# A change to a kernel

A Trainium2 kernel in Tile. Each change is traced through the code before it is run; then its result is given, and at the end why.

## The inputs

From the reference program:

~~~python
D_MODEL = 1024
BATCH = 1
SEQ = 256
DEPTH = 2
N_EVEN = (DEPTH + 1) // 2
N_ODD = DEPTH // 2
D_PLE = 256
EPS = 1e-6
CONV_GROUPS = 8
CONV_GROUP_DIM = 64
CONV_DIM = CONV_GROUPS * CONV_GROUP_DIM
CONV_WIDTH = 3
GMLP_HEADS = 8
GMLP_HEAD_DIM = 64
GMLP_DIM = GMLP_HEADS * GMLP_HEAD_DIM
GMLP_CHUNK = 128
EVEN_IN = 3 * CONV_DIM + 2 * GMLP_DIM
EVEN_MIX = CONV_DIM + GMLP_DIM
MLA_HEADS = 8
MLA_NOPE = 64
MLA_ROPE = 32
MLA_V = 64
MLA_QK = MLA_NOPE + MLA_ROPE
Q_LORA = 384
KV_LORA = 256
ROPE_THETA = 10000.0
ATTN_BLOCK = 128
MLSTM_HEADS = 4
MLSTM_QK = 64
MLSTM_V = 128
MLSTM_CHUNK = 64
ODD_IN = Q_LORA + KV_LORA + MLA_ROPE + 2 * MLSTM_HEADS * MLSTM_QK + 2 * MLSTM_HEADS * MLSTM_V + 2 * MLSTM_HEADS
ODD_MIX = MLA_HEADS * MLA_V + MLSTM_HEADS * MLSTM_V
D_FF = -(-8 * D_MODEL // (3 * 256)) * 256
DEPTH_2 = 1
N_MIXERS = 4
CONV_WIDTH_2 = 31
HGRN_EXPAND = 128
HGRN_HEADS = D_MODEL // HGRN_EXPAND
HGRN_CHUNK = 64
POOL_WINDOWS = (2, 4, 8, 16)
SB_HEADS = 16
def setup_inputs(seed=0):
    out = dict(first_inputs(seed))
    for name, value in second_inputs(seed + 1).items():
        if name != "x":
            out[name + "_2"] = value
    return out
def setup_inputs(seed=0):
    import zlib
    import numpy as np
    out = dict(_drawn_inputs(seed))
    spreads = {}
    factors = {'g_ple': 4.353,
     'ev_g_v': 3.758,
     'od_g_qa': 8.0,
     'od_g_kva': 8.0,
     'od_g_q': 8.0,
     'od_g_k': 8.0,
     'od_g_mh': 4.839,
     'ada_b_2': 5.266,
     'norm_mix_g_2': 8.0,
     'norm_ffn_g_2': 5.127,
     'conv_b_in_2': 8.0,
     'conv_b_dw_2': 8.0,
     'conv_ln_g_2': 8.0,
     'conv_ln_b_2': 8.0,
     'moe_b_rg_2': 8.0,
     'moe_b_re_2': 22.256}
    for name, (base, spread) in spreads.items():
        noise = np.random.default_rng([zlib.crc32(name.encode()), seed]).standard_normal(out[name].shape)
        drawn = base * np.exp(spread * noise) if base else spread * noise
        out[name] = __import__('jax').numpy.asarray(drawn.astype(out[name].dtype))
    for name, factor in factors.items():
        out[name] = (out[name] * factor).astype(out[name].dtype)
    return out
~~~

## The kernel

This version passes the check below. Parts that the changes do not touch are left out, as marked.

~~~python
import math
from contextlib import ExitStack
import concourse.bass as bass
import concourse.tile as tile
from concourse import mybir
from concourse._compat import with_exitstack
F32 = mybir.dt.float32
F32R = mybir.dt.float32r
BF16 = mybir.dt.bfloat16
I32 = mybir.dt.int32
AF = mybir.ActivationFunctionType
ALU = mybir.AluOpType
# ... lines 13 to 15 left out
D = 1024
# ... lines 17 to 19 left out
NEXP = 32
# ... lines 21 to 28 left out
def kernel_body(ctx, tc, A, out, stop=None):
    nc = tc.nc
    V, S, T, G, SP = nc.vector, nc.scalar, nc.tensor, nc.gpsimd, nc.sync
    ctx.enter_context(tc.manual_schedule())
    RING, SPLIT, EARLY, NEXT, WRING = SLOT_PLAN
    SLOTS = RING + SPLIT + EARLY + NEXT + WRING
    const = ctx.enter_context(tc.tile_pool(name="const", bufs=1))
    stats = ctx.enter_context(tc.tile_pool(name="stats", bufs=2))
    xp = ctx.enter_context(tc.tile_pool(name="xp", bufs=1))
    ring = ctx.enter_context(tc.tile_pool(name="ring", bufs=RING))
# ... lines 39 to 47 left out
    def act(o, i, f, scale=1.0, bias=0.0, accum_out=None):
        if accum_out is None:
            return S.activation(o, i, f, bias=bias, scale=scale)
        return S.activation(o, i, f, bias=bias, scale=scale, accum_out=accum_out)
    def tt(o, a, b, op, e=None):
        return (e or V).tensor_tensor(o, a, b, op=op)
    def ts(o, a, s1, s2, op0, op1=None, e=None):
        if op1 is None:
            return (e or V).tensor_scalar(o, a, s1, None, op0=op0)
        return (e or V).tensor_scalar(o, a, s1, s2, op0=op0, op1=op1)
    def stt(o, a, s, b, op0, op1, accum_out=None):
        if accum_out is None:
            return V.scalar_tensor_tensor(o, a, s, b, op0=op0, op1=op1)
        return V.scalar_tensor_tensor(o, a, s, b, op0=op0, op1=op1, accum_out=accum_out)
    def red(o, i, op):
        return V.tensor_reduce(o, i, op=op, axis=AX.X)
    MUL, ADD, SUB, MAX, MIN = ALU.mult, ALU.add, ALU.subtract, ALU.max, ALU.min
# ... lines 65 to 84 left out
        T.matmul(o, lhsT, rhs, start=start, stop=stop_)
# ... lines 86 to 94 left out
    def warm(n):
        if n:
            pt = psum("aux")
            for _ in range(n):
                T.matmul(pt, ones_b, ones_b[:, 0:1].to_broadcast([128, 512]), start=True, stop=True)
# ... lines 100 to 121 left out
    def prep(pieces=1, ahead=RING):
# ... lines 123 to 126 left out
        if k0 == 0:
            while len(raws) < min(i + ahead, len(seq)):
                load(pieces)
            if i in EARLY_AT:
                preload(1 + EARLY_AT.index(i))
# ... lines 132 to 140 left out
        act(hi[:, :f], src, AF.Copy)
# ... lines 142 to 157 left out
    X = xp.tile([128, 2, D], F32, name="X")
# ... lines 159 to 162 left out
    V.memset(ones_b, 1.0)
    ident = const.tile([128, 128], F32, name="ident")
    G.memset(ident, 1.0)
    G.affine_select(out=ident, in_=ident, pattern=[[1, 128]], compare_op=ALU.is_equal, fill=0.0,
                    base=0, channel_multiplier=-1)
    mhalf = const.tile([128, 8], F32, name="mhalf")
    G.memset(mhalf, -0.5)
# ... lines 170 to 172 left out
    G.memset(upper, 1.0)
    G.affine_select(out=upper, in_=upper, pattern=[[1, 128]], compare_op=ALU.is_ge, fill=0.0,
                    base=0, channel_multiplier=-1)
    supper_b = dconst.tile([128, 128], BF16, name="supper_b")
    G.memset(supper_b, 1.0)
    G.affine_select(out=supper_b, in_=supper_b, pattern=[[1, 128]], compare_op=ALU.is_gt, fill=0.0,
                    base=0, channel_multiplier=-1)
    ones = const.tile([128, 128], F32, name="ones")
    G.memset(ones, 1.0)
# ... lines 182 to 196 left out
    def t512(name, pool, bufs=2):
        return pool.tile([128, 512], F32, name=name, tag=name, bufs=bufs)
    x0T = {}
    for h in range(2):
        for g in range(2):
            x0T[h, g] = t512("cs" if h == 0 else "bs", l0).rearrange("p (k t) -> p k t", k=4)
# ... lines 203 to 205 left out
    def power(o, i, n):
        G.tensor_tensor(o, i, mhalf[:, :n], op=ALU.pow)
    def norm_stat(h, want_half=False, e=None):
        ss = stats.tile([128, 2], F32, name="ss", tag=f"ss{h}")
        pt = psum("aux")
        for c in range(2):
            act(pt, X[:, h, c * 512:(c + 1) * 512], AF.Square, scale=D ** -0.5,
                accum_out=ss[:, c:c + 1])
        ms = stats.tile([128, 1], F32, name="ms", tag=f"ms{h}")
        if e is None:
            stt(ms, ss[:, 0:1], EPS, ss[:, 1:2], ADD, ADD)
        else:
            tt(ms, ss[:, 0:1], ss[:, 1:2], ADD, e=e)
# ... lines 219 to 221 left out
        if want_half:
            tt(rs[:, 1:2], rs[:, 0:1], mhalf[:, 0:1], MUL, e=G)
        rstd[h] = rs
    def affine(dst, src, g, sc, bi=None):
        for i in range(4):
            k = 4 * g + i
            act(dst[:, i, :], src[:, i, :], AF.Identity, scale=sc[:, k:k + 1],
                bias=0.0 if bi is None else bi[:, k:k + 1])
    def x_split(h, g, gcol, src, bi=None):
        xf = small.tile([128, 4, 128], F32, name="xf", tag="xf")
        affine(xf, src, g, vc[:, gcol:gcol + 8] if isinstance(gcol, int) else gcol, bi)
        sl = slice(4 * g, 4 * g + 4)
        V.tensor_copy(xTh[:, h, sl, :], xf)
        tt(xTl[:, h, sl, :], xf, xTh[:, h, sl, :].bitcast(F32), SUB)
# ... lines 236 to 241 left out
    def diag_rstd(h):
        dg = small.tile([128, 128], F32, name="dg", tag=f"dg{h}", bufs=1)
        ts(dg, ident, rstd[h][:, 0:1], None, MUL, e=G)
# ... lines 245 to 256 left out
    def half_chunk(pt, n, h, blocks, x_of=xw, k0s=(0, 4), nks=(4, 4), first=True, last=True):
        for bi, w in enumerate(blocks):
            for kk in range(nks[bi]):
                hi, lo = w(kk)
                mm3(pt[:, :n], x_of(h, k0s[bi] + kk), (hi[:, :n], lo[:, :n]),
                    first and bi == 0 and kk == 0,
                    last and bi == len(blocks) - 1 and kk == nks[bi] - 1)
    def dense(n, evac, by_half=False):
# ... lines 265 to 274 left out
        for bi in range(2):
            b = nxt()
            for h in range(2):
                half_chunk(pts[h], n, h, [b], k0s=(4 * bi,), first=bi == 0, last=bi == 1)
                if bi == 1:
                    evac(h, pts[h][:, :n])
    def split_t(dst_hi, dst_lo, tp):
        act(dst_hi, tp, AF.Copy)
        tt(dst_lo, tp, dst_hi.bitcast(F32), SUB)
    def resid(h, n, pt):
        sl = X[:, h, n * 512:(n + 1) * 512]
        tt(sl, sl, pt, ADD)
    def x0_load(h, g):
        SP.dma_start(x0T[h, g], A["xT"][:, h, 4 * g:4 * g + 4, :])
    def x0_split(h, k):
        src, gk = x0T[h, k // 4][:, k % 4, :], vc[:, col["g_mix"] + k:col["g_mix"] + k + 1]
        act(xTh[:, h, k, :], src, AF.Copy, scale=gk)
        stt(xTl[:, h, k, :], src, gk, xTh[:, h, k, :].bitcast(F32), MUL, SUB)
    act(stats.tile([128, 1], F32, name="first", bufs=1), mhalf[:, 0:1], AF.Copy)
# ... lines 294 to 302 left out
    for k in range(4):
# ... lines 304 to 309 left out
        act(hi, src, AF.Copy)
# ... lines 311 to 330 left out
    def rope_tables():
        lp = mid
        posf = lp.tile([128, 2], F32, name="posf", bufs=1)
        V.tensor_copy(posf, pos_i)
        invf = lp.tile([128, 16], F32, name="invf", bufs=1)
        for j in range(16):
            V.memset(invf[:, j:j + 1], float(bass_f32(10000.0 ** (-2.0 * j / 32))))
# ... lines 338 to 340 left out
        for q, shift in enumerate((0.25, 0.0)):
# ... lines 342 to 353 left out
            for h in range(2):
                for w_, gn in enumerate((row("gq_pe"), row("gk_pe"))):
                    V_dst = rope[:, h, w_, q]
                    if q == 0:
                        tt(V_dst, gn.rearrange("p (a f) -> p a f", a=2),
                           kk[:, h:h + 1, :].to_broadcast([128, 2, 16]), MUL)
# ... lines 360 to 365 left out
    tt(wsT, wsT, upper[:, None, :].to_broadcast([128, 8, 128]), MUL, e=G)
    ada_pool, crow = [None], [None, False]
    def ada_load(q):
        while background and background[0][0] <= q - 3:
            background.pop(0)[1]()
        raw = ada_pool[0].tile([128, D], F32, name="ada", tag="ada", bufs=3)
# ... lines 372 to 377 left out
        ada_next.append((q, lambda: stt(raw, raw, 1.0, crow[0], MUL, MUL, accum_out=modc[:, q:q + 1])))
# ... lines 379 to 382 left out
    def ada_rows():
# ... lines 384 to 386 left out
        act(rows_, pt[0:48, 0:128], AF.Copy)
        G.dma_start(ada_row, rows_)
# ... lines 389 to 393 left out
    cs = [None, None]
# ... lines 395 to 397 left out
    V.memset(zcT[:, :, 0:2], 0.0)
    cv = mx.tile([128, 4, 256], F32, name="cv")
    def ev_v(h, pt):
        v_ = t512("gv", mx)
        act(v_, pt, AF.Gelu_apprx_tanh, scale=rstd[h][:, 0:1])
        sq = t512("sq", mx, 1)
        act(sq, v_, AF.Square)
        st = small.tile([128, 8], F32, name="st8", tag=f"st8{h}")
        red(st, sq.rearrange("p (a d) -> p a d", a=8), ADD)
# ... lines 407 to 411 left out
        fill(TG["v"][h], lambda: tt(v8, v8, r8[:, :, None].to_broadcast([128, 8, 64]), MUL))
    def ev_u(h, pt):
        u_ = t512("gu", mx)
        act(u_, pt, AF.Gelu_apprx_tanh, scale=rstd[h][:, 0:1])
        gu[h] = u_
    yb = [None, None]
    def spatial(h):
# ... lines 419 to 425 left out
        tt(m_.rearrange("p (a d) -> p a d", a=8), m_.rearrange("p (a d) -> p a d", a=8),
           vc[:, b0:b0 + 8][:, :, None].to_broadcast([128, 8, 64]), ADD)
# ... lines 428 to 430 left out
        t_ = psum("tp").rearrange("p (k t) -> p k t", k=4)
# ... lines 432 to 434 left out
    def ev_c(h, pt):
        cs[h] = t512("cs", mx)
        act(cs[h], pt, AF.Identity, scale=rstd[h][:, 0:1])
    def ev_x(h, pt):
        zc[h] = cs[h]
        stt(zc[h], pt, rstd[h][:, 0:1], cs[h], MUL, MUL)
        def tr():
# ... lines 442 to 444 left out
            act(zcT[:, :, 2 + 128 * h:130 + 128 * h], t_, AF.Copy)
# ... lines 446 to 453 left out
    def ev_b(h, pt):
        bs[h] = t512("bs", mx)
        act(bs[h], pt, AF.Identity, scale=rstd[h][:, 0:1])
        def tr():
# ... lines 458 to 462 left out
            act(yTh[:, h, 0:4, :], ya, AF.Copy)
# ... lines 464 to 476 left out
    def out_proj(korder, gcol, yw, want_half=False):
        pts = {}
        for n in range(2):
            b = nxt()
            for h in range(2):
                pts[n, h] = psum("mm")
                half_chunk(pts[n, h], 512, h, [b], x_of=yw, k0s=(korder[0],), nks=(4,), last=False)
        b2 = [nxt(True), nxt(True)]
        flush()
        for h in range(2):
            for n in range(2):
                half_chunk(pts[n, h], 512, h, [b2[n]], x_of=yw, k0s=(korder[1],), nks=(4,), first=False)
# ... lines 489 to 492 left out
    def ffn_ple(l, end, mid=None):
# ... lines 494 to 496 left out
        crow[:] = ap_.tile([128, D], F32, name="crow"), False
        G.dma_start(crow[0], row_bcast(A["c"], D))
# ... lines 499 to 502 left out
        at = {}
# ... lines 504 to 508 left out
        def ev_gate(h, pt):
            n = pt.shape[1]
            at[h] = t512("at", ap_, 3)
            act(at[h][:, :n], pt, AF.Silu, scale=rstd[h][:, 0:1])
# ... lines 513 to 535 left out
        for n in range(2):
            pts = [psum("mm"), psum("mm")]
            for bi in range(4):
                b = nxt()
                for h in range(2):
                    half_chunk(pts[h], 512, h, [b], x_of=aw, k0s=(DOWN_K[bi][0],), nks=(DOWN_K[bi][1],),
                               first=bi == 0, last=False)
            b2 = [nxt(True), nxt(True)]
            for h in range(2):
                half_chunk(pts[h], 512, h, b2, x_of=aw, k0s=(DOWN_K[4][0], DOWN_K[5][0]), nks=(4, 4),
                           first=False)
# ... lines 547 to 550 left out
        ppt = ap_.tile([128, 2, D], F32, name="pp", tag="aTl")
# ... lines 552 to 555 left out
        for n in range(2):
            for h in range(2):
# ... lines 558 to 561 left out
                act(pp[h][:, n * 512:(n + 1) * 512], pt, AF.Copy, scale=-0.5)
        hold.clear()
        flush()
        for n in range(2):
            def ev_ple(h, pt, n=n):
                tg = t512("at", ap_, 3)
                act(tg, pt, AF.Tanh, scale=rstd[h][:, 1:2])
                stt(tg, tg, -1.0, pp[h][:, n * 512:(n + 1) * 512], ADD, MUL)
                sl = X[:, h, n * 512:(n + 1) * 512]
                tt(sl, sl, tg, ADD)
                if n == 1:
                    end(h)
# ... lines 574 to 587 left out
    G.memset(cmask, 0.0)
    G.affine_select(out=cmask[:, 128:], in_=cmask[:, 128:], pattern=[[-1, 128]], compare_op=ALU.is_ge,
# ... lines 590 to 593 left out
    def mixer1():
# ... lines 595 to 598 left out
        G.dma_start(gmh, row_bcast(A["g_mh"], 512))
        def tile_of(tag, bufs):
            return lambda name, shape=(128, 512), dt=F32: mp.tile(list(shape), dt, name=name, tag=tag or name, bufs=bufs)
        own, lat, zt, sqt = tile_of(None, 1), tile_of("lat", 6), tile_of("zt", 4), tile_of("sq", 1)
# ... lines 603 to 615 left out
        def sumsq(o, i, n):
            act(sqt("sqj", (128, 512))[:, :n], i, AF.Square, accum_out=o)
        def lat_t(h, src, n, gcol, dh, dl):
# ... lines 619 to 622 left out
            for i in range(n):
                act(xf[:, i, :], t_[:, i, :], AF.Identity, scale=vc[:, gcol + i:gcol + i + 1])
            V.tensor_copy(dh, xf[:, :n, :])
            tt(dl, xf[:, :n, :], dh.bitcast(F32), SUB)
        def ev_a(h, pt):
            za[h] = zt(f"za{h}")
            act(za[h][:, :296], pt, AF.Identity, scale=rstd[h][:, 0:1])
# ... lines 630 to 636 left out
        def rope_apply(o, src, w_, h, nh):
            def b(q, i=None):
                t_ = rope[:, h, w_, q]
                if i is None:
                    return t_.rearrange("p a f -> p (a f)")[:, None, :].to_broadcast([128, nh, 32])
                return t_[:, i:i + 1, :].to_broadcast([128, nh, 16])
# ... lines 643 to 647 left out
        def ev_b(h, pt):
            ql[h] = zt(f"ql{h}")
            act(ql[h][:, :384], pt, AF.Identity, scale=rstd[h][:, 0:1])
# ... lines 651 to 664 left out
        def gates():
# ... lines 666 to 670 left out
            def log():
                act(af, af, AF.Exp, scale=-1.0)
# ... lines 673 to 678 left out
        def gates2(lf):
# ... lines 680 to 684 left out
            V.tensor_copy(F_, pt[:, 0:8].rearrange("p (h a) -> p h a", h=2))
# ... lines 686 to 688 left out
        def arow(h):
            t_ = psum("tp").rearrange("p (k t) -> p k t", k=4)
            for i in range(4):
                T.transpose(t_[:, i, :], mstat["a"][:, h, i:i + 1].to_broadcast([128, 128]), ident)
            cm = cmask[:, 128:256][:, None, :]
            if h == 0:
                W[0] = [own("w0a", (128, 2, 128)), own("w0b", (128, 2, 128))]
                W[1] = [own("w1a", (128, 2, 256)), own("w1b", (128, 2, 256))]
                for j in range(2):
                    tt(W[0][j], t_[:, 2 * j:2 * j + 2, :], cm.to_broadcast([128, 2, 128]), ADD)
                    V.tensor_copy(W[1][j][:, :, 0:128], t_[:, 2 * j:2 * j + 2, :])
            else:
                for j in range(2):
                    tt(W[1][j][:, :, 128:256], t_[:, 2 * j:2 * j + 2, :], cm.to_broadcast([128, 2, 128]), ADD)
# ... lines 703 to 709 left out
            act(em, em, AF.Exp, scale=-1.0)
# ... lines 711 to 714 left out
        def ev_c(h, pt):
            mqk[h] = zt(f"mqk{h}")
            act(mqk[h], pt, AF.Identity, scale=rstd[h][:, 0:1])
            def tr():
# ... lines 719 to 721 left out
                act(mT[:, :, h * 128:(h + 1) * 128], t_, AF.Copy)
            fill(TG["ct"][h], tr)
        def norm8(src, n, name):
            sq = sqt("sq8", (128, 8, n))
            act(sq, src, AF.Square)
            st = small.tile([128, 8], F32, name="st8", tag="st8" + name)
            red(st, sq, ADD)
# ... lines 729 to 731 left out
            return r8[:, :, None].to_broadcast([128, 8, n])
        def head_t(h, src, g, dst, scale=None):
# ... lines 734 to 736 left out
            if scale is None:
                act(dst, t_[0:96], AF.Copy)
            else:
                act(dst, t_[0:96], AF.Identity, scale=scale)
# ... lines 741 to 743 left out
        def k_scale(h):
            kk[h] = b3(f"kk{h}")
            tt(kk[h][:, :, 0:64], kn[h], heads["k", h], MUL)
            V.tensor_copy(kk[h][:, :, 64:96], kp[h].to_broadcast([128, 8, 32]))
# ... lines 748 to 760 left out
        def ev_v(h, pt):
            mv[h] = own(f"mv{h}")
            act(mv[h], pt, AF.Identity, scale=rstd[h][:, 0:1])
        def ev_o(h, pt):
            mo[h] = own(f"mo{h}")
            act(mo[h], pt, AF.Tanh, scale=rstd[h][:, 1:2])
# ... lines 767 to 770 left out
        def s1(g):
# ... lines 772 to 778 left out
            stt(P[g], pt, qk_scale, m_[:, None, :].to_broadcast([128, n, w_]), MUL, ADD)
# ... lines 780 to 782 left out
            for i in range(n):
                act(P[g][:, i, :], P[g][:, i, :], AF.Exp, bias=mx_[:, i:i + 1],
                    accum_out=rsum[h][:, hd + i:hd + i + 1])
        def s2(g):
# ... lines 787 to 791 left out
            act(PT[g], t_, AF.Copy)
# ... lines 793 to 801 left out
        def s4(h):
            V.reciprocal(rsum[h], rsum[h])
            y_ = lat("yc", (128, 8, 64))
            tt(y_, pvt[h].rearrange("p (a d) -> p a d", a=8), rsum[h][:, :, None].to_broadcast([128, 8, 64]), MUL)
# ... lines 806 to 824 left out
        def m2(g):
# ... lines 826 to 832 left out
            act(swT[g], t_[:, :n, :], AF.Copy)
# ... lines 834 to 843 left out
        def m4(h):
# ... lines 845 to 849 left out
            V.reciprocal(nd, nd)
            hm = zt("hm", (128, 4, 128))
            for a in range(2):
                tt(hm[:, 2 * a:2 * a + 2, :], pvt["m", h][:, 256 * a:256 * a + 256].rearrange("p (s d) -> p s d", s=2),
                   nd.rearrange("p (s a) -> p a s", s=2)[:, a, :][:, :, None].to_broadcast([128, 2, 128]), MUL)
            sq = sqt("sqm", (128, 4, 128))
            act(sq, hm, AF.Square)
            st = small.tile([128, 4], F32, name="stm", tag="stm")
            red(st, sq, ADD)
# ... lines 859 to 863 left out
        def m4b(h):
            hm, r4 = mstat["y", h], mstat["r", h]
            ts(r4, r4, -0.5, None, MUL)
            tt(hm, hm, r4[:, :, None].to_broadcast([128, 4, 128]), MUL)
# ... lines 868 to 881 left out
        for h in range(2):
            kn[h], vv[h] = zt(f"kn{h}", (128, 8, 64)), own(f"vv{h}", (128, 8, 64))
            for n in range(2):
# ... lines 885 to 889 left out
                act(kn[h][:, 4 * n:4 * n + 4, :], pv[:, :, 0:64], AF.Identity, scale=rq[h][:, 0:1])
                act(vv[h][:, 4 * n:4 * n + 4, :], pv[:, :, 64:128], AF.Identity, scale=rq[h][:, 0:1])
# ... lines 892 to 895 left out
        for h in range(2):
            qs[h] = b3(f"qs{h}")
            for n in range(2):
# ... lines 899 to 901 left out
                act(qs[h][:, 4 * n:4 * n + 4, :], pt[:, :384].rearrange("p (a d) -> p a d", a=4),
                    AF.Identity, scale=rq[h][:, 2:3])
# ... lines 904 to 962 left out
    def preload(n):
        while len(moe_w) < min(n, 6 * NEXP):
            q = len(moe_w)
            pair, r = divmod(q, 12)
            s_ = q % SLOTS
            if s_ < EARLY:
                t_ = early.tile([128, 2048], F32, name="ew", tag="ew")
            elif s_ < EARLY + NEXT:
                t_ = nexts.tile([128, 2048], F32, name="nw", tag="nw")
            elif s_ < EARLY + NEXT + RING:
                t_ = ring.tile([128, 2048], F32, name="raw", tag="raw")
            elif s_ < EARLY + NEXT + RING + WRING:
                t_ = wring.tile([128, 2048], F32, name="wr", tag="wr")
            else:
                t_ = split.tile([128, 2048], F32, name="hl", tag="hl")
            if q < 6 * NEXP - 2:
                SP.dma_start(t_, A["moe"][2 * pair + r % 2, r // 2])
            moe_w.append(t_)
            if q == 6 * NEXP - 1:
                for c in range(2):
                    for e in range(2):
                        o, i = (w_.rearrange("p (k c n) -> p k c n", k=2, c=2)[:, :, c, :]
                                for w_ in (moe_w[q - 1 + e], A["moe"][2 * pair + e, 5]))
                        SP.dma_start(o, i)
# ... lines 987 to 989 left out
    nexts = ctx.enter_context(tc.tile_pool(name="nexts", bufs=NEXT, reuse_waits="tile"))
    preload(EARLY + NEXT)
# ... lines 992 to 1006 left out
    G.dma_start(wcv, A["w_conv"])
    wsh = wcv.rearrange("p (m n) -> p m n", m=8)
    wtap = cu.tile([128, ONDVE, 31], F32, name="wtap")
    G.dma_start(wtap, A["w_tap"])
    UW = 288
    taps, u4, reads = {}, {}, []
    def conv_taps_w(m):
        taps[m] = cu.tile([128, 32, 32], F32, name="taps", tag="taps", bufs=3)
        tt(taps[m], wsh[:, m, :, None].to_broadcast([128, 32, 32]),
           eye[:, None, :].to_broadcast([128, 32, 32]), MUL, e=G)
    def conv_u(m, pt):
        sg = cu.tile([128, 256], F32, name="sg", tag="sg", bufs=2)
        act(sg, pt[:, 256:512], AF.Tanh, scale=0.5, bias=hbias[:, 8 + m:9 + m])
        a_ = cu.tile([128, 256], F32, name="a_", tag="a_", bufs=2)
        act(a_, pt[:, 0:256], AF.Identity, scale=0.5, bias=hbias[:, m:m + 1])
        if m < ONDVE:
            u = cu.tile([128, UW], F32, name=f"u{m}")
        else:
            u = cu.tile([128, UW], F32, name="u", tag="u", bufs=2)
            G.memset(u[:, 286:UW], 0.0)
        G.memset(u[:, 0:30], 0.0)
# ... lines 1028 to 1034 left out
        G.dma_start(ud, u)
# ... lines 1036 to 1044 left out
    G.memset(per_d, 1.0 / D)
    sums = {"pool": None, "dve": None}
    kept, squared = [], []
    def conv_sums(m):
        sq = squares[:, len(squared) % 2, :]
        squared.append(m)
        act(sq, yc[:, m, :], AF.Square)
        new = (yc[:, m, :], sq)
# ... lines 1053 to 1063 left out
        elif sums["pool"] is None:
            sums["pool"] = squares[:, 2:4, :]
            for i in range(2):
                G.tensor_copy(sums["pool"][:, i, :], new[i])
        else:
            for i in range(2):
                tt(sums["pool"][:, i, :], sums["pool"][:, i, :], new[i], ADD, e=G)
# ... lines 1071 to 1115 left out
    for h in range(2):
# ... lines 1117 to 1120 left out
        for m in range(3):
# ... lines 1122 to 1126 left out
            act(um[m, h], o, AF.Copy)
# ... lines 1128 to 1149 left out
    def r_start():
        iota_i = small.tile([128, 512], I32, name="iota_i", tag="xf")[:, 0:64]
        G.iota(iota_i, pattern=[[1, 64]], base=0, channel_multiplier=0)
        V.tensor_copy(iota64, iota_i)
        ts(iom, iota64[:, 0:32], -64.0, None, ADD)
        ts(iota64, iota64, -FAR, None, ADD)
        wr = vc[:, col["w_r"]:col["w_r"] + 288].rearrange("p (k n) -> p k n", k=8)
        gs = small.tile([128, 512], F32, name="gs", tag="xf")[:, 0:288].rearrange("p (k n) -> p k n", k=8)
        tt(gs, wr, modc[:, 24:32, None].to_broadcast([128, 8, 36]), MUL)
        shw = rtile("shw", 36, pool=cp)
        red(shw, gs.rearrange("p k n -> p n k"), ADD)
        gw = wr
        tt(gw, wr, moe_g[:, :, None].to_broadcast([128, 8, 36]), MUL)
# ... lines 1163 to 1170 left out
    def r_transpose(h, g):
        t_ = psum("tp").rearrange("p (k t) -> p k t", k=4)
# ... lines 1173 to 1176 left out
        if g == 0 or h == 1:
            act(dst, t_, AF.Copy)
        else:
            V.tensor_copy(dst, t_)
# ... lines 1181 to 1185 left out
    def first(l, n, v, i=None):
# ... lines 1187 to 1191 left out
    def r_choose(h):
# ... lines 1193 to 1195 left out
        ig = first(lg[:, h, 0:4], 4, vg)
# ... lines 1197 to 1199 left out
        tt(em.rearrange("p (g e) -> p g e", g=4), lg[:, h, 4:36].rearrange("p (g e) -> p g e", g=4),
           out_[:, :, None].to_broadcast([128, 4, 8]), ADD)
        i1 = first(em, 32, v1)
# ... lines 1203 to 1205 left out
        first(em, 32, v2, i2)
        stt(asg[:, h, :], iom, i2, o1, EQ, ADD)
        def gates():
# ... lines 1209 to 1213 left out
            act(eg, lg[:, h, 0:4], AF.Exp, bias=nv[:, 0:1], accum_out=sg_)
            act(p2_, v2, AF.Exp, bias=nv[:, 1:2])
            stt(p1_, p2_, 1.0, sg_, ADD, MUL)
            V.reciprocal(p1_, p1_)
# ... lines 1218 to 1221 left out
    def r_rank():
# ... lines 1223 to 1229 left out
        act(cnt, rp[:, 64:96], AF.Copy)
# ... lines 1231 to 1233 left out
    for step in TG["plan"].split():
# ... lines 1235 to 1240 left out
        elif step == "o":
            preload(len(moe_w) + 1)
# ... lines 1243 to 1248 left out
        elif step == "R":
# ... lines 1250 to 1259 left out
    wring = ctx.enter_context(tc.tile_pool(name="wring", bufs=WRING, reuse_waits="tile"))
    preload(EARLY + NEXT + RING + WRING)
# ... lines 1262 to 1266 left out
    for i in range(2):
        for h in range(2):
            T.matmul(cs_[i][:, h:h + 1], sums["dve"][:, i, h * 128:(h + 1) * 128], per_d, start=True, stop=True)
        if i == 0:
            V.tensor_copy(mo_[:, 0:2], cs_[0][:, 0:2])
            tt(mo_[:, 2:4], mo_[:, 0:2], mo_[:, 0:2], MUL)
    warm(W_[2])
    for i in range(2):
        T.transpose(mb[:, i * 128:(i + 1) * 128], mo_[:, i:i + 1].to_broadcast([128, 128]), ident)
# ... lines 1276 to 1278 left out
    for i in range(2):
        T.transpose(rb[:, i * 128:(i + 1) * 128], lv[:, 2 + i:3 + i].to_broadcast([128, 128]), ident)
    g1row = cp.tile([128, D], F32, name="g1row", tag="row")
    G.dma_start(g1row, row_bcast(ada_row[16:24, :], D))
# ... lines 1283 to 1287 left out
    def ln_act(m):
        act(yc[:, m, :], yc[:, m, :], AF.Silu, scale=vc[:, cg + m:cg + m + 1], bias=vc[:, cb + m:cb + m + 1])
        act(xTh[:, :, m, :], yc[:, m, :].rearrange("p (h t) -> p h t", h=2), AF.Copy)
# ... lines 1291 to 1305 left out
    def xn_hi(h):
        for c in range(2):
            sl = slice(512 * c, 512 * c + 512)
            act(xn[0][:, h, sl], X[:, h, sl], AF.Copy, scale=rstd[h][:, 0:1])
    def xn_lo(h, c):
        sl = slice(512 * c, 512 * c + 512)
        stt(xn[1][:, h, sl], X[:, h, sl], rstd[h][:, 0:1], xn[0][:, h, sl].bitcast(F32), MUL, SUB)
# ... lines 1313 to 1342 left out
    norm_stat(1, e=G)
# ... lines 1344 to 1354 left out
    moe = ctx.enter_context(tc.tile_pool(name="moe", bufs=1, side="right", reuse_waits="tile"))
    psm = ctx.enter_context(tc.tile_pool(name="psm", bufs=1, space=PSUM))
    def pbank(tag):
        return psm.tile([128, 512], F32, name=tag, tag=tag, bufs={"acc": 4, "gu": 2, "w": 2}[tag])
    preload(SLOTS)
    yhl = moe.tile([128, 2, D], F32R, name="yhl")
    yh, yl = yhl[:, 0, :], yhl[:, 1, :]
    xg = moe.tile([128, 8, 256], F32, name="xg")
    def gather_out(k, src, n):
        o = xg[:, k, :n]
        if k % 2:
            ts(o, src, moe_g[:, k:k + 1], modc[:, 24 + k:25 + k], MUL, ADD)
        else:
            act(o, src, AF.Identity, scale=moe_g[:, k:k + 1], bias=modc[:, 24 + k:25 + k])
    def gather(oh, n):
        for g in range(2):
            tp = pbank("w").rearrange("p (k t) -> p k t", k=4)
            for i in range(4):
                k = 4 * g + i
                for h in range(2):
                    T.matmul(tp[:, i, :n], X[:, h, k * 128:(k + 1) * 128], oh[:, h, :n], start=h == 0, stop=h == 1)
            for i in range(4):
                gather_out(4 * g + i, tp[:, i, :n], n)
    def gather2(oh, gs):
        for g in gs:
            tp = pbank("w").rearrange("p (k t) -> p k t", k=2)
            for i in range(2):
                k = 2 * g + i
                for h in range(2):
                    for j in range(2):
                        T.matmul(tp[:, i, :], xn[j][:, h, k * 128:(k + 1) * 128], oh[:, h, :],
                                 start=j + h == 0, stop=j + h == 2)
            for i in range(2):
                gather_out(2 * g + i, tp[:, i, :], 256)
    def way_back(oh_g, n, into=None):
        tp = pbank("w")
        for h in range(2):
            T.transpose(tp[:n, h * 128:(h + 1) * 128], oh_g[:, h, :n], ident)
        if into is None:
            og_ = moe.tile([128, 2, 128], F32R, name="ogT", tag="ogT", bufs=1)
            gc = moe.tile([128, 1], F32, name="gc", tag="gc", bufs=2)
            red(gc, tp[:, 0:256], ADD)
            ts(og_.rearrange("p h t -> p (h t)"), tp[:, 0:256], 0.0, None, ALU.not_equal)
            return og_, gc
        V.tensor_copy(into[:n], tp[:n, 0:256].rearrange("p (h t) -> p h t", h=2))
        return into
    def expert(weights, n_e, between=None, after0=None, s0=0):
        n = 64 * n_e
        pg, pu = pbank("gu"), pbank("gu")
        for b in range(4):
            ws = weights(b)
            o = pg if b < 2 else pu
            for kk in range(4):
                for e in range(n_e):
                    k = 4 * (b % 2) + kk
                    T.matmul(o[64 * e:64 * e + 64, :], xg[:, k, s0 + 64 * e:s0 + 64 * e + 64],
                             ws[e][:, kk * 512:(kk + 1) * 512], start=k == 0, stop=k == 7)
            if b == 0 and after0 is not None:
                after0()
            if b == 1:
                hid = moe.tile([128, 512], F32, name="hid", tag="hid", bufs=1)
                act(hid[:n], pg[:n], AF.Silu)
                if between is not None:
                    between()
        tt(hid[:n], pu[:n], hid[:n], MUL)
        return hid
    def down(hid, weights, n_e, y, before=lambda j: None, gates_of=None, final=False):
        n = 64 * n_e
        before(0)
        tp = pbank("w").rearrange("p (k t) -> p k t", k=4)
        for i in range(4):
            T.transpose(tp[:, i, :n], hid[:n, i * 128:(i + 1) * 128], ident[:n, :n])
        hT = hid.rearrange("p (k t) -> p k t", k=4)
        act(hT[:, :, :n], tp[:, :, :n], AF.Copy)
        before(1)
        py = [pbank("w"), pbank("w")]
        def part(b, kk, c, e):
            k = 2 * (b - 4) + kk
            T.matmul(py[c][64 * e:64 * e + 64, :], hT[:, k, 64 * e:64 * e + 64],
                     ws[e][:, kk * 1024 + c * 512:kk * 1024 + (c + 1) * 512], start=k == 0, stop=k == 3)
# ... lines 1435 to 1441 stand in the diff
                stt(y[:, sl], py[c], gc, end[0][:, sl], MUL, MUL)
            else:
                act(yh[:, sl], py[c], AF.Copy, scale=gc)
                stt(yl[:, sl], py[c], gc, yh[:, sl].bitcast(F32), MUL, SUB)
        for b in range(4, 6):
            ws = weights(b)
            before(b)
            if final and b == 5:
                for kk in range(2):
                    for e in range(2):
                        part(b, kk, 0, e)
# ... lines 1453 to 1458 stand in the diff
                return
            for kk in range(2):
                for c in range(2):
                    for e in range(n_e):
                        part(b, kk, c, e)
        for c in range(2):
            out(c)
    acc = {(h, c): pbank("acc") for h in range(2) for c in range(2)}
# ... lines 1467 to 1474 stand in the diff
    NP = NEXP // 2
    onehots, backs = {}, {}
    def pair_slots(i):
        t_ = moe.tile([128, 2, 128], F32, name="oh", tag="oh_g", bufs=1)
        for h in range(2):
            for e in range(2):
                q = 2 * i + e
                ts(t_[:, h, 64 * e:64 * e + 64], iota64, rank[:, h, q:q + 1], gate[:, h, q:q + 1], EQ, MUL)
        onehots[i] = t_
    def two_pairs(i):
        t_ = moe.tile([128, 2, 256], F32R, name="oh2", tag="oh2", bufs=1)
        for h in range(2):
# ... lines 1487 to 1492 stand in the diff
        R = ring.tile([128, 2048], F32, name="raw", tag="raw").rearrange("p (h d) -> p h d", h=2)
        G.dma_start(rows_[0:1, 0:D], row_bcast(ada_row[40:48, :], D, 1))
        G.dma_start(rows_[0:1, D:2 * D], A["final_g"])
        end.extend([rows_[:, 0:D], rows_[:, D:2 * D], R, ring.tile([128, 2048], F32, name="raw", tag="raw")])
    def spread(j, on_dve=()):
        for c in range(2):
            sl = slice(512 * c, 512 * c + 512)
            pt = pbank("w")
            T.matmul(pt, ones[0:1, :], end[j][0:1, sl], start=True, stop=True)
            if c in on_dve:
                V.tensor_copy(end[j][:, sl], pt)
            else:
                act(end[j][:, sl], pt, AF.Copy)
    def gather_up(h):
        for c in range(2):
            sl = slice(512 * c, 512 * c + 512)
            tt(end[2][:, h, sl], acc[h, c], end[0][:, sl], MUL)
            tt(end[2][:, h, sl], end[2][:, h, sl], X[:, h, sl], ADD)
    prev = None
    ones2 = [two_pairs(0)]
    xn_lo(1, 0)
    gather2(ones2[0], (0, 1))
    xn_lo(1, 1)
    more = moe.tile([128, 32], F32, name="more", tag="more")
    upto = rtile("upto", 32, pool=moe)
    before = rtile("before", 32, pool=moe)
    nblk = moe.tile([1, 1], I32, name="nblk")
    def start():
        gather2(ones2[0], (2, 3))
        for f in late:
            f()
        pair_slots(0)
        ts(more, cnt, 64.0, None, ALU.is_gt)
        for lim in (128.0, 192.0):
            stt(more, cnt, lim, more, ALU.is_gt, ADD)
        V.tensor_tensor_scan(upto, ones[:, 0:32], more, 0.0, op0=MUL, op1=ADD)
        tt(before, upto, more, SUB)
        V.tensor_copy(nblk, upto[0:1, 31:32])
# ... lines 1531 to 1537 stand in the diff
            ts(oe, upto, bt, None, ALU.is_gt)
            stt(oe, before, bt, oe, ALU.is_le, MUL)
            tmp = moe.tile([128, 32], F32, name="more", tag="more")
            sel = moe.tile([128, 8], F32, name="sel")
            def pick(j, src):
                tt(tmp, src, oe, MUL)
                red(sel[:, j:j + 1], tmp, ADD)
            for h in range(2):
                pick(h, rank[:, h, :])
                pick(2 + h, gate[:, h, :])
            pick(4, before)
            pick(5, iota64[:, 0:32])
            tt(sel[:, 6:7], bt, sel[:, 4:5], SUB)
            ts(sel[:, 6:7], sel[:, 6:7], 1.0, 64.0, ADD, MUL)
            ts(sel[0:1, 5:6], sel[0:1, 5:6], FAR, None, ADD)
            eid = moe.tile([1, 1], I32, name="eid")
            V.tensor_copy(eid, sel[0:1, 5:6])
            e_reg = nc.values_load(eid[0:1, 0:1], engines=(mybir.EngineType.SP,), min_val=0, max_val=NEXP - 1)
            oh_r = spare[:, D + 288:D + 544].rearrange("p (h t) -> p h t", h=2)
            oh_g = moe.tile([128, 2, 128], F32, name="oh", tag="oh_g", bufs=1)
            for h in range(2):
                tt(sel[:, h:h + 1], sel[:, h:h + 1], sel[:, 6:7], SUB)
                for t_, sc in ((oh_r, rstd[h][:, 0:1]), (oh_g, sel[:, 2 + h:3 + h])):
                    ts(t_[:, h, 0:64], iota64, sel[:, h:h + 1], sc, EQ, MUL)
# ... lines 1562 to 1568 stand in the diff
            down(hid, weights, 1, spare[:, 0:D])
            for h in range(2):
                combine(h, og_, spare[:, 0:D], False, False, 64)
            ts(bt, bt, 1.0, None, ADD)
    def spread_ends():
        spread(0)
        spread(1, on_dve=(0, 1))
    for i in range(NP):
# ... lines 1577 to 1583 stand in the diff
                combine2(j, prev[0], i == 1, final)
                if final:
                    gather_up(j)
            if i % 2 and not final and j == 0:
                gather2(ones2[0], (0, 1, 2, 3))
            if j == 1:
# ... lines 1590 to 1597 stand in the diff
            ones2[0] = two_pairs(i + 1)
        hid = expert(weights, 2, spread_ends if final else None, None if i else start, 128 * (i % 2))
        down(hid, weights, 2, end[3] if final else None, back, gates_of=lambda i=i: backs[i][1], final=final)
        prev = backs[i]
    last, R, frow = {}, end[2], end[1]
    og_, y = prev[0], end[3]
    og32 = og_.bitcast(F32)
# ... lines 1605 to 1613 stand in the diff
            tt(R[:, h, sl], R[:, h, sl], acc[h, c], ADD)
            act(hid, R[:, h, sl], AF.Square, scale=D ** -0.5, accum_out=ss[h][:, c:c + 1])
    for h in range(2):
        ts(ss[h][:, 0:1], ss[h][:, 0:1], EPS, ss[h][:, 1:2], ADD, ADD, e=G)
        last[h] = stats.tile([128, 1], F32, name="fr", tag=f"fr{h}", bufs=1)
        power(last[h], ss[h][:, 0:1], 1)
    for c in range(2):
        sl = slice(512 * c, 512 * c + 512)
        tt(fin[:, sl], R[:, 1, sl], frow[:, sl], MUL)
    for c in range(2):
        sl = slice(512 * c, 512 * c + 512)
        stt(R[:, 0, sl], R[:, 0, sl], last[0], frow[:, sl], MUL, MUL)
        SP.dma_start(out[0, 0:128, sl], R[:, 0, sl])
        act(fin[:, sl], fin[:, sl], AF.Copy, scale=last[1])
        S.dma_start(out[0, 128:256, sl], fin[:, sl])
def bass_f32(x, bits=24):
    m, e = math.frexp(x)
    return math.ldexp(round(m * (1 << bits)), e - bits)
# ... lines 1632 to 1638 stand in the diff
TG = {
    "v": (6, 6),
    "sp": (17, 36),
    "yt": (12, 12),
    "xt": (17, 8),
    "bt": (13, 9),
    "bd": (8, 3, 2),
    "at": (37, 0),
    "pt": 21,
    "la": (10, 21),
    "lq": (0, 0),
    "ga": (15, 2, 4, 8, 4, 10),
    "ct": (8, 10),
    "c0": (18, 12, 6, 4, 0, 8),
    "c1": (2, 10, 4, 3, 8, 4, 4, 0, 1, 4, 4, 0),
    "c2": (7, 3, 0, 13, 0, 2, 0, 0, 2, 3, 3, 9, 3, 0, 7, 3),
    "c3": (1, 4, 1, 17, 4, 10, 0, 1, 1, 4, 4, 3, 7, 9, 0),
    "cx": (23, 0),
    "tu": 10,
    "rt": (13, 21, 16),
    "no": 1,
    "bg": (12, 10),
    "w": (0, 0, 0, 3, 10, 0, 19, 4, 5, 2),
    "plan": "R i3 i4 r i5 i6 t r c2 i7 c3 s c4 r p p p c5 c7 c6",
}
PIVOT = (2, 3)
K8 = ((0, 4), (4, 4))
DOWN_K = ((0, 4), (4, 4), (8, 4), (12, 2), (14, 4), (18, 4))
FULL = DFF // 512
def weight_plan():
    plan = []
    def cols(name, l, ks, spans):
        for c0, n in spans:
            for k0, nk in ks:
                plan.append((nk, [(name, l, k0, c0, n)]))
    def ffn_ple(l):
        for j in range(FULL):
            cols("w_gate", l, K8, [(512 * j, 512)])
            cols("w_up", l, K8, [(512 * j, 512)])
        for k0, nk in K8:
            plan.append((nk, [("w_gate", l, k0, 512 * FULL, 256), ("w_up", l, k0, 512 * FULL, 256)]))
        cols("w_down", l, DOWN_K, [(0, 512), (512, 512)])
        cols("w_ple_proj", l, [(0, 2)], [(0, 1024)])
        cols("w_ple_gate", l, K8, [(0, 512), (512, 512)])
    cols("ev_w_in", 0, K8, [(2048, 512), (1536, 512), (512, 512), (1024, 512), (0, 512)])
    for ks in ([(4, 4)], [(0, 4)]):
        cols("ev_w_out", 0, ks, [(0, 512), (512, 512)])
    ffn_ple(0)
    for k0, nk in K8:
        plan.append((nk, [("od_w_in", 0, k0, 384, 288), ("od_w_in", 0, k0, 2208, 8)]))
    cols("od_w_in", 0, K8, [(0, 384), (672, 512)])
    cols("od_w_kv_up", 0, [(0, 2)], [(0, 1024)])
    cols("od_w_q_up", 0, [(0, 3)], [(0, 384), (384, 384)])
    cols("od_w_in", 0, K8, [(1184, 512), (1696, 512)])
    for ks in ([(4, 4)], [(0, 4)]):
        cols("od_w_out", 0, ks, [(0, 512), (512, 512)])
    ffn_ple(1)
    for m in range(8):
        plan.append((8, [("conv_w_in_2", 0, 0, 128 * m, 128), ("conv_w_in_2", 0, 0, 1024 + 128 * m, 128)]))
    cols("conv_w_out_2", 0, K8, [(0, 512), (512, 512)])
    return plan
COLS = (("g_mix", 16), ("g_ffn", 16), ("g_ple", 16), ("ev_w_conv", 12), ("ev_b_s", 8),
        ("norm_mix_g_2", 8), ("conv_b_in_2", 16), ("conv_b_dw_2", 8), ("conv_ln_g_2", 8),
        ("conv_ln_b_2", 8), ("od_g_qa", 3), ("od_g_kva", 2), ("g_q", 1), ("g_k", 1),
        ("norm_ffn_g_2", 8), ("ada_b", 48), ("w_r", 288))
ROWS = (("gq_pe", 32), ("gk_pe", 32), ("b_gate", 8), ("b_r", 36))
def offsets(plan, value):
    out, o = {}, 0
    for name, n in plan:
        out[name] = value(o, n)
        o += n
    return out, o
def col_plan():
    return offsets(COLS, lambda o, n: o)
def row_plan():
    return offsets(ROWS, lambda o, n: (o, n))
def lay_out(I):
    import numpy as np
    f4 = np.float32
    plan = weight_plan()
# ... lines 1719 to 1730 left out
    w32 = np.concatenate([np.asarray(I["conv_w_dw_2"])[0], np.zeros((1, D), f4)])
# ... lines 1732 to 1738 left out
    return {
# ... lines 1740 to 1749 left out
        "ada": np.asarray(I["ada_w_2"])[0].T.reshape(48, 128, D),
        "g_v": np.asarray(I["ev_g_v"]).reshape(1, 512),
        "g_mh": np.asarray(I["od_g_mh"]).reshape(1, 512),
        "moe": np.stack([
# ... lines 1754 to 1757 left out
        "final_g": np.asarray(I["final_g_2"]).reshape(1, D),
        "c": np.asarray(I["c_2"]).reshape(1, D),
# ... lines 1760 to 1776 left out
~~~

## The check

Each version is built for the chip and then run in the instruction-level simulator with its race detector on. The run must end, and the outputs must be finite and agree with the reference within bounds. A version can fail by a data race, a semaphore race, a deadlock, NaN or inf, wrong values, a read of memory that it has not written, or a refusal by the build. The simulator fills memory that was never written with NaN and refuses most reads of bytes that still belong to an earlier tile. Tile gives a tile its slot at its first write; tiles of one tag take their slots in the order in which the code first writes them, while other ready work may be reordered; a deadlock over slots is found when the kernel is built.

## Change 1, to the kernel above

~~~diff
--- before.py
+++ after.py
@@ -1435,7 +1435,7 @@
         def out(c):
             sl = slice(512 * c, 512 * c + 512)
             if gates_of is None:
-                (act(y[:n, sl], py[c][:n], AF.Copy) if c else V.tensor_copy(y[:n, sl], py[c][:n]))
+                tt(y[:n, sl], py[c][:n], end[0][:n, sl], MUL)
                 return
             gc = gates_of()
             if final:
@@ -1453,6 +1453,8 @@
                 out(0)
                 act(yh[:, 0:512], y[:, 0:512], AF.Copy)
                 tt(yl[:, 0:512], y[:, 0:512], yh[:, 0:512].bitcast(F32), SUB)
+                for h in range(2):
+                    T.matmul(acc[h, 1], zo[:, 0:1].to_broadcast([1, 128]), zo[:, 1:2].to_broadcast([1, 512]), start=True, stop=False)
                 for kk, e in ((0, 0), (1, 0), (0, 1), (1, 1)):
                     part(b, kk, 1, e)
                 out(1)
@@ -1467,8 +1469,8 @@
     def combine(h, og_, y, first, last, n=128, cs=(0, 1)):
         for c in cs:
             T.matmul(acc[h, c], og_[:n, h, :], y[:n, c * 512:(c + 1) * 512], start=first, stop=last)
-    def combine2(h, og_, first, last, cs=(0, 1)):
-        for c in cs:
+    def combine2(h, og_, first, last):
+        for c in range(2):
             sl = slice(512 * c, 512 * c + 512)
             T.matmul(acc[h, c], og_[:, h, :], yh[:, sl], start=first, stop=False)
             T.matmul(acc[h, c], og_[:, h, :], yl[:, sl], start=False, stop=last)
@@ -1487,6 +1489,9 @@
             tt(t_[:, h, :].rearrange("p (q s) -> p q s", q=4), iota64[:, None, :].to_broadcast([128, 4, 64]),
                rank[:, h, 2 * i:2 * i + 4, None].to_broadcast([128, 4, 64]), EQ)
         return t_
+    zo = moe.tile([1, 2], BF16, name="zo")
+    G.memset(zo[:, 0:1], 0.0)
+    G.memset(zo[:, 1:2], 1.0)
     end = []
     def start_ends():
         rows_ = ring.tile([128, 2048], F32, name="raw", tag="raw")
@@ -1531,7 +1536,7 @@
     def more_blocks():
         bt = rtile("bt", 1, pool=moe)
         V.memset(bt, 0.0)
-        spare = end[3]
+        spare = nexts.tile([128, 2048], F32, name="nw", tag="nw")
         n_more = nc.values_load(nblk[0:1, 0:1], min_val=0, max_val=7)
         with tc.For_i(0, n_more, 1):
             oe = spare[:, D + 256:D + 288]
@@ -1562,7 +1567,7 @@
             gather(oh_r, 64)
             og_ = way_back(oh_g, 64, into=spare[:, D:D + 256].rearrange("p (h t) -> p h t", h=2))
             def weights(b):
-                t_ = nexts.tile([128, 2048], F32, name="nw", tag="nw")
+                t_ = wring.tile([128, 2048], F32, name="wr", tag="wr")
                 SP.dma_start(t_, A["moe"][bass.ds(e_reg, 1), b].rearrange("a p n -> p (a n)"))
                 return [t_]
             hid = expert(weights, 1)
@@ -1577,7 +1582,7 @@
         final = i == NP - 1
         def weights(b, i=i, final=final):
             q = 12 * i + 2 * b
-            preload(q + SLOTS if final else min(q + SLOTS, 12 * (NP - 1) + AT_LOOP))
+            preload(q + SLOTS)
             return moe_w[q:q + 2]
         def back(j, i=i, prev=prev, final=final):
             if prev is not None and j < 2:
@@ -1590,8 +1595,6 @@
                 backs[i] = way_back(onehots[i], 128)
             if i == NP - 2 and j == 5:
                 start_ends()
-        if final:
-            more_blocks()
         if i:
             pair_slots(i)
         if i % 2 and not final:
@@ -1605,9 +1608,12 @@
     fin = nexts.tile([128, 2048], F32, name="nw", tag="nw")[:, 0:D]
     ss = [stats.tile([128, 2], F32, name="fs", tag=f"fs{h}", bufs=1) for h in range(2)]
     for h in range(2):
-        combine2(h, og_, True, True, cs=(0,))
+        T.matmul(acc[h, 0], og_[:, h, :], yh[:, 0:512], start=True, stop=False)
+    more_blocks()
     for h in range(2):
-        combine(h, og32, y, True, True, cs=(1,))
+        T.matmul(acc[h, 0], og_[:, h, :], yl[:, 0:512], start=False, stop=True)
+    for h in range(2):
+        combine(h, og32, y, False, True, cs=(1,))
     for c in range(2):
         sl = slice(512 * c, 512 * c + 512)
         for h in range(2):
@@ -1632,7 +1638,6 @@
 SLOT_PLAN = 3, 8, 3, 2, 5
 SCRATCH = 2048
 EARLY_AT = (74, 77, 80)
-AT_LOOP = 8
 ONDVE = 2
 LN_AHEAD = 2
 LATE = (6, 7)
~~~

### Trace

1. Hunks in order.
- a. `out(c)`, branch `gates_of is None`: the copy becomes `tt(y[:n, sl], py[c][:n], end[0][:n, sl], MUL)`; reads a "w" bank and `end[0]`.
- b. Final `down`: two matmuls with `start=True, stop=False` into `acc[h, 1]` from broadcasts of `zo`.
- c. `combine2` loses `cs`.
- d. New tile `zo`, `[1, 2]` BF16, two GpSimd memsets.
- e. `spare` becomes a new "nw" tile instead of `end[3]`.
- f. Loop weights move from tag "nw" to tag "wr".
- g. `preload(q + SLOTS)` on every trip.
- h. `more_blocks()` leaves the pair loop.
- i. Tail: `acc[h, 0]` opened with `yh`, then `more_blocks()`, then `yl`; `combine` on c=1 with `first=False`.
- j. `AT_LOOP` removed.

2. Hunk a. One PSUM input and one SBUF input on VectorE, both from partition 0, n = 64, fp32 output to SBUF: legal. Who writes `end[0]`? `start_ends` fills row 0 by DMA at i = 14, j = 5, and `spread(0)` fills all partitions in the final `expert`. `more_blocks` now follows both. The factor is needed: `gather_up` has already folded the earlier `acc` into `R` times `end[0]`, and the tail adds `acc` unscaled with `tt(R[:, h, sl], R[:, h, sl], acc[h, c], ADD)`. The overflow rows therefore have to carry `end[0]` themselves, as the final pair's do through `stt(y[:, sl], py[c], gc, end[0][:, sl], MUL, MUL)`. The gate enters through `og_` from `way_back(oh_g, 64, into=...)`. The arithmetic agrees.

3. Hunks b, d. `zo` is bound before the pair loop calls `down`, and both columns are memset before any read. The stationary operand is `[1, 128]` of 0.0, the moving one `[1, 512]` of 1.0, both bf16; K = 1, output 128 × 512 fp32, one bank. The product is zero. By the Trainium skill, "PSUM — Partial Sum Buffer", a first matmul clears the bits of its bank on the quadrants written, overwrites, and sets the bits on its columns; so `acc[h, 1]` holds 0.0 with all bits set. Does this destroy unread sums? In the final `down`, `before(0)` and `before(1)` run `combine2(j, prev[0], i == 1, final)` with `last` true and `gather_up(j)`, which reads `acc[h, c]`. Both precede b = 5 in program order, and the write-after-read on the `acc` tile is a tracked dependency. Neighbours on TensorE are `part(b, kk, 0, e)` into `py[0]` and `part(b, kk, 1, e)` into `py[1]`, "w" banks distinct from the "acc" banks. The K = 1 matmul and the later K = 128 and K = 64 writers of `acc[h, 1]` all start at partition 0, so they share one row tile and differ in K; the same page warns that different row tiles must not write one bank at once. Between it and the next writer of `acc[0, 1]` stand four `part` matmuls, the two `yh` matmuls and the loop entry; the next writers also wait on data produced after `out(1)`.

4. Hunk i, accumulation. `acc[h, 0]`: start with `yh[:, 0:512]`, then per loop trip `combine(h, og_, spare[:, 0:D], False, False, 64)` adds, then `yl[:, 0:512]` stops. `acc[h, 1]`: zero start, loop adds, then `og32` × `y[:, 512:1024]` stops. Each of the four accumulators is a full bank, so no start flag in the loop ("w", "gu") clears their bits. With zero trips the sums equal the old ones. `yl`, `y = end[3]` and `og_` (tag "ogT", bufs 1) are read after the loop: the loop's `out` writes `spare` only, and `way_back` with `into` allocates neither "ogT" nor "gc". All three survive.

5. Hunk g. `SLOTS` = 3+8+3+2+5 = 21. Slot classes of `q % 21`: 0–2 early, 3–4 nexts, 5–7 ring, 8–12 wring, 13–20 split. `preload(q + 21)` allocates up to index q+20, whose slot belonged to q−1, already read in program order. Trip i = 0, b = 0: 21, nothing new. Middle trip i = 7, b = 3: q = 90, up to index 110. Trip i = 14: b = 0 gives q = 168, up to 188; b = 1 gives 191, up to 190; b = 2 gives 193, capped to 192, so index 191 is allocated and the four split DMAs for 190 and 191 are issued. 190 % 21 = 1 and 191 % 21 = 2 are early; their predecessors 169 and 170 are read at b = 0 and b = 1. Index 190 is first written before 191 in the c = 0 pass. The old cap was 188, so indices 188–191 merely come earlier. Index 188 is split (slot 20), 189 early: no ring or nexts tile is added.

6. Ring at `start_ends`. Ring indices 173, 174, 175 are read at i = 14, b = 2 and 3, before j = 5; the three new "raw" tiles fit three buffers. No later ring index exists (194 > 191).

7. Hunk e, tag "nw", 2 buffers. The last weight tiles are 171 and 172, read at i = 14, b = 1 and 2. Then `fin` and `spare` are allocated: two tiles, two buffers. `fin` is created first but first written after the loop; `spare` is first written inside it. Slots are given at first write, and both are free, so `spare` takes one and `fin` the other; neither waits for the other. The suspicion: `spare` is created outside `For_i` while every access lies inside. Before the change `spare` was `end[3]`, also created outside and first written in the loop at `oe`, but kept live afterwards. How the builder places the release of a tile used only in a loop body the Trainium skill does not say; the printed lines show no cycle either way, because the second buffer serves `fin`. Reads in `spare`: `oe` (D+256..D+288), `oh_r` columns 0:64, `into[:64]`, `y[:64]`; each is written earlier in the same trip over the range read.

8. Hunk f, tag "wr", 5 buffers. Last weight tiles 176–180; 180 is read at i = 15, b = 0. All are finished before the loop. Six tiles per trip over five buffers: the sixth (b = 5) waits for the first (b = 0), whose matmuls precede it. No new space is taken, the shape being the same.

9. Hunk h, tags in the loop at its new place. "hid" has one buffer, and the tail uses the name in `act(hid, R[:, h, sl], AF.Square, ...)`. If that is the final pair's tile, it would stay live across the loop while `expert(weights, 1)` asks for the same single buffer. The printed span 1605–1613 must be checked: `fin`, `ss`, four combine lines, and `for c`, `sl`, `for h` make nine lines, exactly 1605–1613. The next lines are the `tt` and the `act(hid, ...)`. There is no reallocation. So `hid` at kernel level is the tile returned at i = 15; the loop's `hid` is a local of `more_blocks`.

10. Following it. Final tile `hid` holds the only "hid" buffer from its Silu at i = 15 until its last access, the Square in the tail. That Square reads `R` after `tt(R, R, acc[h, c], ADD)`, which depends on the stopping matmuls after the loop. The loop body's `moe.tile([128, 512], F32, name="hid", tag="hid", bufs=1)` is first written by `act(hid[:n], pg[:n], AF.Silu)` and needs that buffer released. The release waits on the tail, the tail waits on the loop, and the loop waits on the release. In the old order the loop ran before the final `expert`, when the previous `hid` was dead. The cycle is static, independent of the trip count.

11. Remaining: "oh_g" is last read by `way_back` in the final `back(1)`; "more" and the "w"/"gu" banks are dead before the loop; `ss` is first written after it. Hunks c and j leave no dangling use.

12. Weighing. Values, initialisation and banks hold. The slot cycle on "hid" is certain on every schedule and is met at build, ahead of any possible bank conflict. The forecast is a deadlock over the "hid" slot.

Verdict before the run: it deadlocks (chance of passing: 7 in 100).

### Result

The version deadlocked.

~~~text
DeadlockException: Deadlock detected!
Tile hid_8993 (needed by I-8899, BassTileLoopBlock from kernel.py::1541) is waiting for a slot of tag 'hid' (without tag= or offset=, a tile's tag is its name) of pool 'moe' (bufs=1); all of that tag's slots are held by hid_8793.
If the tiles on a line above must be live at the same time, raise bufs= for their tag or give some of them another tag.
  line 1778, in kernel: with tile.TileContext(nc) as tc:
~~~

## Trying a fix

Step 10 found this fault: `hid_8793`, the final pair's tile kept live by the tail's Square, holds the one 'hid' buffer that the loop block's `hid_8993` needs. The tail needs its own scratch tile, requested after `more_blocks()`; no second buffer is required.

~~~diff
--- before.py
+++ after.py
@@ -1611,4 +1611,5 @@
         T.matmul(acc[h, 0], og_[:, h, :], yh[:, 0:512], start=True, stop=False)
     more_blocks()
+    hid = moe.tile([128, 512], F32, name="hid", tag="hid", bufs=1)
     for h in range(2):
         T.matmul(acc[h, 0], og_[:, h, :], yl[:, 0:512], start=False, stop=True)
~~~

The final pair's `hid` now ends with its `part` matmuls, before the loop; the loop takes the buffer, and the tail's tile takes it afterwards for the Square. No space is added and nothing reads the scratch. The remaining risk is a fault behind this one: `spare` is touched only inside the loop, and the zeroing matmuls use another K than the later writers of `acc[h, 1]`. Both look sound, so a pass is likely. Chance of passing: 80 in 100.

The patched version passed the check.

The run confirms that the "hid" cycle is gone and that values and races pass with the new order; the patched version was not run on a chip. The patch cures the fault for the check. It gives up no part of the change, and no overlap, since the Square already had to follow the loop. The pass does not prove any hunk alone.

## Why change 1 failed

The deciding rule comes from the message: tiles of one tag that must be live together need that many buffers. A scratch output, too, is an access that keeps its tile live, as the Square does here. The passing kernel has the same `act(hid, ...)` in its tail. There `if final: more_blocks()` protected it, by running the loop before the final `expert` took the slot. With a tile of its own for the Square, the final pair's tile ends inside `down`, and three holders take the slot in turn.

On a chip. The build stops while the instructions are being ordered, so no program exists and nothing reaches a chip.

The trace in hindsight. Steps 9 and 10 decided it: lines 1605–1613 recount to nine, with no new `hid` tile among them. Step 7 left the release of `spare` open; the patched version keeps `fin` and `spare` as the change wrote them and builds, so two "nw" buffers serve both. The row-tile concern of step 3 does not arise: the zeroing matmuls and the next writers of `acc[h, 1]` all start at partition 0, one row tile. Besides, those writers read `y` or `spare`, which other engines fill from banks that TensorE writes after the zeroing matmuls, and matmuls complete in program order. With no trips that data comes from `out(1)` itself, not from after it as step 3 says.

To carry over. When a dynamic loop is moved later in a kernel, list every tag that its body allocates and check whether an outer tile of that tag, including one reused as scratch output, is still accessed after the loop with no buffer to spare.
